# A change to a kernel

A Trainium2 kernel in Tile. Each change is traced through the code before it is run; then its result is given, and at the end why.

## The inputs

From the reference program:

~~~python
D_MODEL = 2048
BATCH = 1
SEQ = 512
DEPTH = 1
GRID_W = 64
CTX_LEN = 256
HG_WIDTH = 1024
HY_WIDTH = D_MODEL - HG_WIDTH
HG_HEAD_DIM = 128
HG_HEADS = HG_WIDTH // HG_HEAD_DIM
HG_ROW_HEADS = HG_HEADS // 2
CHUNK = 64
SHORT_CONV = 3
N_BANDS = 16
FILTER_EMB = 1 + 2 * N_BANDS
FILTER_HIDDEN = 64
FILTER_TARGET = 1e-2
FAST_DECAY_PCT = 0.3
SLOW_DECAY_PCT = 1.5
FILTER_SHIFT = 0.05
D_FF = 4 * D_MODEL
N_MOD = 6
PROJ_WIDTH = 5 * HG_WIDTH + 3 * HY_WIDTH
EPS = 1e-6
kernel_name = "hgrn2_hyena_parallel_prefix_block"
_drawn_inputs = setup_inputs
def setup_inputs(seed: int = 0) -> dict:
    key = jax.random.key(seed)
    ks = jax.random.split(key, 24)
    nrm = lambda k, shape, scale: scale * jax.random.normal(k, shape, jnp.float32)
    return {
        "x": nrm(ks[0], (BATCH, SEQ, D_MODEL), 1.0),
        "c": nrm(ks[1], (BATCH, D_MODEL), 1.0),
        "ctx": nrm(ks[2], (BATCH, CTX_LEN, D_MODEL), 1.0),
        "c_ctx": nrm(ks[3], (D_MODEL,), 1.0),
        "w_ada": nrm(ks[4], (DEPTH, D_MODEL, N_MOD * D_MODEL), 0.5 * D_MODEL ** -0.5),
        "b_ada": nrm(ks[5], (DEPTH, N_MOD * D_MODEL), 0.02),
        "norm1_g": 1.0 + nrm(ks[6], (DEPTH, D_MODEL), 0.05),
        "w_in": nrm(ks[7], (DEPTH, D_MODEL, PROJ_WIDTH), D_MODEL ** -0.5),
        "hgrn_lb_logits": nrm(ks[8], (2, DEPTH + 1, HG_WIDTH), 0.5),
        "hgrn_norm_g": 1.0 + nrm(ks[9], (DEPTH, HG_WIDTH), 0.05),
        "hy_conv_w": nrm(ks[10], (DEPTH, SHORT_CONV, 3 * HY_WIDTH), SHORT_CONV ** -0.5),
        "hy_conv_b": nrm(ks[11], (DEPTH, 3 * HY_WIDTH), 0.02),
        "flt_w1": nrm(ks[12], (DEPTH, FILTER_EMB, FILTER_HIDDEN), FILTER_EMB ** -0.5),
        "flt_b1": nrm(ks[13], (DEPTH, FILTER_HIDDEN), 0.1),
        "flt_freq": 1.0 + nrm(ks[14], (DEPTH, FILTER_HIDDEN), 0.05),
        "flt_w2": nrm(ks[15], (DEPTH, FILTER_HIDDEN, FILTER_HIDDEN), FILTER_HIDDEN ** -0.5),
        "flt_b2": nrm(ks[16], (DEPTH, FILTER_HIDDEN), 0.1),
        "flt_w3": nrm(ks[17], (DEPTH, FILTER_HIDDEN, 2 * HY_WIDTH), FILTER_HIDDEN ** -0.5),
        "hy_bias": nrm(ks[18], (DEPTH, HY_WIDTH), 0.5),
        "w_out": nrm(ks[19], (DEPTH, D_MODEL, D_MODEL), D_MODEL ** -0.5),
        "norm2_g": 1.0 + nrm(ks[20], (DEPTH, D_MODEL), 0.05),
        "w_mlp1": nrm(ks[21], (DEPTH, D_MODEL, D_FF), D_MODEL ** -0.5),
        "w_mlp2": nrm(ks[22], (DEPTH, D_FF, D_MODEL), D_FF ** -0.5),
        "final_norm_g": 1.0 + nrm(ks[23], (D_MODEL,), 0.05),
    }
def setup_inputs(seed=0):
    import zlib
    import numpy as np
    out = dict(_drawn_inputs(seed))
    spreads = {}
    factors = {'ctx': 8.0,
     'c_ctx': 8.0,
     'hgrn_norm_g': 8.0,
     'hy_conv_b': 3.914,
     'flt_freq': 4.067,
     'norm2_g': 3.552}
    for name, (base, spread) in spreads.items():
        noise = np.random.default_rng([zlib.crc32(name.encode()), seed]).standard_normal(out[name].shape)
        drawn = base * np.exp(spread * noise) if base else spread * noise
        out[name] = __import__('jax').numpy.asarray(drawn.astype(out[name].dtype))
    for name, factor in factors.items():
        out[name] = (out[name] * factor).astype(out[name].dtype)
    return out
~~~

## The kernel

This version passes the check below. Parts that the changes do not touch are left out, as marked.

~~~python
import math
import numpy as np
import concourse.bacc as _bacc
import concourse.bass as bass
from concourse import mybir
from concourse.bass_utils import run_bass_kernel_spmd
from concourse.masks import make_identity
from concourse.tile import TileContext
F32 = mybir.dt.float32
F32R = mybir.dt.float32r
BF16 = mybir.dt.bfloat16
U32 = mybir.dt.uint32
AF = mybir.ActivationFunctionType
ALU = mybir.AluOpType
P = 128
L = 512
LC = 256
D = 2048
KB = D // P
W = 1024
H = 8
DFF = 8192
CH = 64
NCH = L // CH
EPS = 1e-6
RAW, WB = 3, 3
MISC_QUEUE = "scalar"
NPRE, PRE_CTX = 2, 0
DVE_ROWS = (1, 3, 5)
FILTER_AT = {0: (0, 1, 2, 3)}
def constants():
    f = np.float32
    pos = np.arange(L, dtype=f)[:, None]
    t = pos / f(L - 1)
    bands = np.linspace(1e-4, 15, 16, dtype=f)[None, :]
    ang = bands * f(2.0 * math.pi) * pos / f(L)
    z = np.concatenate([t, np.cos(ang), -np.sin(ang)], axis=-1).astype(f)
    order = np.concatenate([np.arange(0, L, 2), np.arange(1, L, 2)])
    z_t = np.ascontiguousarray(z[order].T)
    neg_t = np.ascontiguousarray(-t[order, 0].reshape(4, P).T)
    delta = np.abs(np.linspace(math.log(1e-2) / 1.5, math.log(1e-2) / 0.3, W)).astype(f)[None]
    j = np.arange(256)[:, None].astype(np.float64)
    m = np.arange(256)[None, :].astype(np.float64)
    ae = math.pi * (2 * m + 1) * (2 * j) / 1024
    ao = math.pi * (2 * m + 1) * (2 * j + 1) / 1024
    mats = np.stack([np.cos(ae), np.cos(ao), np.sin(ae), np.sin(ao), np.cos(ae).T, np.sin(ae).T])
    mats = np.ascontiguousarray(mats.reshape(6, 2, P, 256).transpose(2, 0, 1, 3)).astype(f)
    a = np.arange(CH)
    tri = np.zeros((P, 2, P), np.uint32)
    for i in range(2):
        sl = slice(i * CH, (i + 1) * CH)
        tri[sl, 0, sl] = a[:, None] <= a[None, :]
        tri[sl, 1, sl] = a[:, None] >= a[None, :]
    return {"k_zt": z_t, "k_negt": neg_t, "k_delta": delta, "k_mats": mats, "k_tri": tri}
class Stop(Exception):
    pass
def build(nc, tc, A, out, dbg=None, stop=None):
    stack = []
    try:
        body(nc, tc, A, out, stack, dbg or {}, stop)
    except Stop:
        pass
    while stack:
        stack.pop()[1].__exit__(None, None, None)
def body(nc, tc, A, out, stack, dbg, stop):
    act, vec, pe, dma = nc.scalar, nc.vector, nc.tensor, nc.sync.dma_start
    mdma = getattr(nc, MISC_QUEUE).dma_start
    right = "right"
    tt = lambda o, x, y, op: vec.tensor_tensor(out=o, in0=x, in1=y, op=op)
    def pool(name, bufs=1, **kw):
        p = tc.tile_pool(name=name, bufs=bufs, **kw)
        t = p.__enter__()
        stack.append((name, p))
        return t
    def close(name):
        i = next(i for i, (n, _) in enumerate(stack) if n == name)
        stack.pop(i)[1].__exit__(None, None, None)
    def dump(name, ap):
        if name in dbg:
            dma(dbg[name], ap)
    def check(name):
        if stop == name:
            raise Stop
    w_ada, w_in, w_out = A["w_ada"][0], A["w_in"][0], A["w_out"][0]
    w1, w2 = A["w_mlp1"][0], A["w_mlp2"][0]
    GP = pool("G")
    PS = pool("PS", space=bass.MemoryType.PSUM)
    DR = pool("DR", space=bass.MemoryType.DRAM)
    def bank(i):
        return PS.tile([P, 512], F32, tag=f"b{i}", name=f"bank{i}")
    mixs = [DR.tile([P, 512], F32, name=f"mixs{i}") for i in range(16)]
    kscr = [DR.tile([P, 4 * 512], F32, name=f"kscr{i}") for i in range(4)]
    qscr = [DR.tile([P, 512], F32, name=f"qscr{i}") for i in range(NPRE)]
    gscr = [DR.tile([P, 512], F32, name=f"gscr{i}") for i in range(NPRE)]
    grow = DR.tile([2, D], F32, name="grow")
    ident = GP.tile([P, P], F32, name="ident")
    make_identity(nc, ident)
    ones = GP.tile([P, P], F32, name="ones")
    vec.memset(ones, 1.0)
    eps = GP.tile([P, 1], F32, name="eps")
    vec.memset(eps, EPS)
    MP = pool("M", side=right)
    mat = MP.tile([P, 2, 4, 2, 256], F32R, name="mat")
    AP_ = pool("A")
    WP = pool("W")
    HP = pool("H", side=right)
    def wraw():
        return WP.tile([P, 1024], F32, tag="raw", bufs=RAW, name="raw")
    def wsplit(raw, n=1024):
        hi = WP.tile([P, 1024], F32R, tag="whi", bufs=WB, name="whi")
        lo = WP.tile([P, 1024], F32R, tag="wlo", bufs=WB, name="wlo")
        act.copy(hi[:, :n], raw[:, :n])
        tt(lo[:, :n], raw[:, :n], hi[:, :n].bitcast(F32), ALU.subtract)
        return hi, lo
    class Stream:
        def __init__(self, items, la=RAW, sa=WB - 1):
            self.items, self.la, self.sa, self.side = items, la, sa, None
            self.raw, self.sp, self.nl, self.ns, self.n = {}, {}, 0, 0, 0
        def advance(self):
            while self.nl < min(len(self.items), self.n + self.la + 1):
                t = wraw()
                ap = self.items[self.nl]
                dma(t.rearrange("p (k n) -> p k n", n=ap.shape[1]), ap.rearrange("(k p) n -> p k n", p=P))
                self.raw[self.nl] = t
                self.nl += 1
            while self.ns < min(self.nl, self.n + self.sa + 1):
                self.sp[self.ns] = wsplit(self.raw.pop(self.ns))
                self.ns += 1
        def get(self):
            self.advance()
            hi, lo = self.sp.pop(self.n)
            n = self.items[self.n].shape[1]
            self.n += 1
            if self.side:
                self.side()
            return (t.rearrange("p (k n) -> p k n", n=n) for t in (hi, lo))
    class Side:
        def __init__(self, tasks, total):
            self.tasks, self.rate, self.due = list(tasks), len(tasks) / total, 0.0
        def __call__(self):
            self.due += self.rate
            while self.due >= 1.0 and self.tasks:
                self.tasks.pop(0)()
                self.due -= 1.0
        def flush(self):
            while self.tasks:
                self.tasks.pop(0)()
    def mm3(ps, wh, wl, xh, xl, start, stop_):
        pe.matmul(ps, wh, xh, start=start, stop=False, skip_group_check=True)
        pe.matmul(ps, wh, xl, start=False, stop=False, skip_group_check=True)
        pe.matmul(ps, wl, xh, start=False, stop=stop_, skip_group_check=True)
    def rsqrt_small(v, scale, pl, tag, add=EPS):
        n = v.shape[1]
        m = pl.tile([P, n], F32, tag=tag + "rm", name=tag + "rm")
        q = pl.tile([P, n], F32, tag=tag + "rq", name=tag + "rq")
        vec.tensor_scalar(out=m, in0=v, scalar1=scale, scalar2=add, op0=ALU.mult, op1=ALU.add)
        act.activation(out=v, in_=m, func=AF.Sqrt)
        vec.reciprocal(v, v)
        tt(q, v, v, ALU.mult)
        tt(q, q, m, ALU.mult)
        vec.tensor_scalar(out=q, in0=q, scalar1=-0.5, scalar2=1.5, op0=ALU.mult, op1=ALU.add)
        tt(v, v, q, ALU.mult)
    def make_u(u, xp, t, scale, bias):
        act.activation(out=t, in_=xp, func=AF.Identity, scale=scale, bias=bias)
        act.copy(u[:, 0], t)
        tt(u[:, 1], t, u[:, 0].bitcast(F32), ALU.subtract)
    c16 = HP.tile([P, 2, 16], F32, name="c16")
    dma(c16[:, 0], A["c"][0].rearrange("(p k) -> p k", k=16))
    dma(c16[:, 1], A["c_ctx"].rearrange("(p k) -> p k", k=16))
    sil = GP.tile([P, 16, 2], F32, name="sil")
    sig = HP.tile([P, 2, 16], F32, name="sig")
    act.activation(out=sig, in_=c16, func=AF.Sigmoid)
    for i in range(2):
        tt(sil[:, :, i], sig[:, i], c16[:, i], ALU.mult)
    def ada_view(k0, nk, c0, n):
        return w_ada.rearrange("(p k) n -> p k n", k=16)[:, k0:k0 + nk, c0:c0 + n]
    ring = [("wa", HP, 2), ("raw", WP, RAW), ("whi", WP, WB), ("wlo", WP, WB)]
    slots = [(t, p, n) for t, p, n in ring for _ in range(n)]
    nslot = [0]
    def load_wa(p):
        r = []
        for i in range(8):
            t, pl, n = slots[nslot[0] % len(slots)]
            nslot[0] += 1
            wa = pl.tile([P, 2, 2, 256], F32, tag=t, bufs=n, name="wa")
            for j in range(2):
                dma(wa[:, :, j, :], ada_view(i * 2, 2, j * D + p * 256, 256))
            r.append(wa)
        return r
    was = {0: load_wa(0)}
    def rows_to_cols(name, parts):
        n = sum(p.shape[0] for p in parts)
        st = HP.tile([P, P], F32, tag="vst", bufs=2, name="vst")
        r = 0
        for ap in parts:
            dma(st[r:r + ap.shape[0], :], ap)
            r += ap.shape[0]
        ps = bank(7)
        pe.transpose(ps[:, 0:n], st[0:n, :], ident[0:n, 0:n])
        t = GP.tile([P, n], F32, name=name)
        vec.tensor_copy(out=t, in_=ps[:, 0:n])
        return t
    rw = lambda ap: ap.rearrange("(r p) -> r p", p=P)
    v1 = rows_to_cols("v1", [rw(A["b_ada"][0]), rw(A["norm1_g"][0]), rw(A["norm2_g"][0])])
    bada, g1n, g2n = v1[:, 0:96], v1[:, 96:112], v1[:, 112:128]
    xs = []
    ss = HP.tile([P, 4], F32, name="ss")
    for i in range(4):
        t = HP.tile([P, D], F32, tag=f"x{i}", name=f"x{i}")
        dma(t, A["x"][0][i * P:(i + 1) * P, :])
        xs.append(t)
    for i in range(4):
        jk = AP_.tile([P, D], BF16, tag=f"A{8 + i}", name="junk")
        act.activation(out=jk, in_=xs[i], func=AF.Square, accum_out=ss[:, i:i + 1])
    rsqrt_small(ss, 1.0 / D, HP, "x")
    for i in range(4):
        act.activation(out=xs[i], in_=xs[i], func=AF.Copy, scale=ss[:, i:i + 1])
    MAGIC = 1.5 * 2.0 ** 23
    C1 = 6.28125
    C2 = 2.0 * math.pi - 6.28125
    PI = float(np.float32(3.1415925))
    rnf = GP.tile([P, 8], F32, name="rnf")
    flt = {}
    def ga(shape=(P, 512)):
        return WP.tile(list(shape), F32, tag="ga", bufs=3, name="ga")
    def gacc(shape=(P, 512)):
        return WP.tile(list(shape), F32, tag="gacc", bufs=1, name="gacc")
    def load_mat(dst, j, i):
        m = ga()
        mdma(m, A["k_mats"][:, i].rearrange("p a b -> p (a b)"))
        h_, l_ = (dst[:, s, j].rearrange("p a b -> p (a b)") for s in range(2))
        act.copy(h_, m)
        tt(l_, m, h_.bitcast(F32), ALU.subtract)
    def filter_mlp():
        zt = ga((33, 512))
        mdma(zt, A["k_zt"])
        fw1 = HP.tile([33, 64], F32, name="fw1")
        mdma(fw1, A["flt_w1"][0])
        fw2 = HP.tile([64, 64], F32, name="fw2")
        mdma(fw2, A["flt_w2"][0])
        fv = HP.tile([64, 3], F32, name="fv")
        for i, n in enumerate(("flt_b1", "flt_b2", "flt_freq")):
            mdma(fv[:, i:i + 1], A[n][0].rearrange("(p o) -> p o", o=1))
        negt = HP.tile([P, 4], F32, name="negt")
        mdma(negt, A["k_negt"])
        def sine_layer(w, rhs, bias, h):
            ps = bank(5)
            pe.matmul(ps[0:64, :], w, rhs, start=True, stop=True)
            y, n = ga((64, 512)), ga((64, 512))
            vec.tensor_scalar(out=y, in0=ps[0:64, :], scalar1=bias, scalar2=fv[:, 2:3], op0=ALU.add, op1=ALU.mult)
            vec.tensor_scalar(out=n, in0=y, scalar1=1.0 / (2.0 * math.pi), scalar2=MAGIC, op0=ALU.mult, op1=ALU.add)
            vec.tensor_scalar(out=n, in0=n, scalar1=-MAGIC, scalar2=None, op0=ALU.add)
            vec.scalar_tensor_tensor(out=y, in0=n, scalar=-C1, in1=y, op0=ALU.mult, op1=ALU.add)
            vec.scalar_tensor_tensor(out=y, in0=n, scalar=-C2, in1=y, op0=ALU.mult, op1=ALU.add)
            vec.tensor_scalar(out=y, in0=y, scalar1=PI, scalar2=-PI, op0=ALU.min, op1=ALU.max)
            act.activation(out=h, in_=y, func=AF.Sin)
            return h
        h1 = sine_layer(fw1, zt, fv[:, 0:1], gacc((64, 512)))
        h2 = sine_layer(fw2, h1, fv[:, 1:2], HP.tile([64, 512], F32, name="h2"))
        w3 = []
        for j in range(2):
            t = AP_.tile([64, 2, 2, 256], F32, tag=f"A{14 + j}", name="w3")
            for s in range(2):
                mdma(t[:, :, s], A["flt_w3"][0][:, s * W + j * 512:s * W + j * 512 + 512].rearrange("p (g c) -> p g c", g=2))
            w3.append(t)
        dl = AP_.tile([P, W], F32, tag="A13", name="dl")
        mdma(dl, A["k_delta"].broadcast_to([P, W]))
        flt.update(h2=h2, negt=negt, w3=w3, dl=dl)
    def forward(banks, q, ut):
        ps = bank(banks[q])
        for m in range(2):
            for jt in range(2):
                ms = slice(m * P, (m + 1) * P)
                mm3(ps[:, m * 256:(m + 1) * 256], mat[:, 0, q, jt, ms], mat[:, 1, q, jt, ms],
                    ut[:, jt, 0], ut[:, jt, 1], m == 0 and jt == 0, jt == 1)
        return ps
    def filter_group(g):
        c0 = g * 256
        w3, dl = flt["w3"][g // 2][:, g % 2], flt["dl"][:, c0:c0 + 256]
        hbr = HP.tile([1, 2, 256], F32, tag="hbr", name="hbr")
        mdma(hbr[:, 0], A["hy_bias"][:, c0:c0 + 256])
        fs, sq = [], []
        for par in range(2):
            f = HP.tile([P, 2, 2, 256], F32, tag=f"ff{par}", name="ff")
            for jt in range(2):
                i = 2 * par + jt
                ps = bank(4 + i)
                pe.matmul(ps, flt["h2"][:, i * P:(i + 1) * P], w3.rearrange("p a b -> p (a b)"), start=True, stop=True)
                e = ga((P, 256))
                act.activation(out=e, in_=dl, func=AF.Exp, scale=flt["negt"][:, i:i + 1])
                vec.scalar_tensor_tensor(out=f[:, jt], in0=e.unsqueeze(1).broadcast_to([P, 2, 256]), scalar=0.05,
                                         in1=ps.rearrange("p (s c) -> p s c", s=2), op0=ALU.add, op1=ALU.mult)
            if par == 0:
                vec.memset(f[0:1, 0, 1, :], 0.0)
            s2 = HP.tile([P, 2, 512], F32, tag=f"fs{par}", name="fsq")
            act.activation(out=s2, in_=f.rearrange("p j s c -> p j (s c)"), func=AF.Square)
            fs.append(f)
            sq.append(s2)
        tt(sq[0], sq[0], sq[1], ALU.add)
        ps = bank(5)
        for jt in range(2):
            pe.matmul(ps[0:2, :], ones[:, 0:2], sq[0][:, jt], start=jt == 0, stop=jt == 1)
        sr = HP.tile([1, 256], F32, tag="sr", name="sr")
        act.copy(sr, ps[0:1, 256:512])
        tt(sr, ps[0:1, 0:256], sr, ALU.add)
        ps = bank(6)
        for b in range(2):
            pe.matmul(ps[:, 2 * b:2 * b + 2], sr[0:1, b * P:(b + 1) * P], ones[0:1, 0:2], start=True, stop=True)
        vec.tensor_copy(out=rnf[:, 2 * g:2 * g + 2], in_=ps[:, 0:4].rearrange("p (b t) -> p b t", t=2)[:, :, 0])
        act.activation(out=hbr[:, 1], in_=sr, func=AF.Sqrt)
        tt(hbr[:, 0], hbr[:, 0], hbr[:, 1], ALU.mult)
        tt(fs[0][0:1, 0, 0, :], fs[0][0:1, 0, 0, :], hbr[:, 0], ALU.add)
        kv = kscr[g].rearrange("p (a b) -> p a b", a=4)
        sc = 1.0 / 512
        for s, op in ((0, ALU.add), (1, ALU.subtract)):
            tl = []
            for par in range(2):
                d_ = HP.tile([P, 2, 2, 256], F32R, tag=f"fs{par}", name="fsd")
                t = gacc((P, 2, 256))
                tt(t, fs[par][:, :, 0], fs[par][:, :, 1], op)
                act.copy(d_[:, :, 0], t)
                tt(d_[:, :, 1], t, d_[:, :, 0].bitcast(F32), ALU.subtract)
                tl.append(d_)
            bs = ga()
            act.activation(out=bs, in_=forward((4, 5, 6, 7), 2 * s + 1, tl[1]), func=AF.Copy, scale=sc)
            a = forward((4, 5, 6, 7), 2 * s, tl[0])
            kt = HP.tile([P, 2, 512], F32, tag="fk", name="kt")
            vec.scalar_tensor_tensor(out=kt[:, 0], in0=a, scalar=sc, in1=bs, op0=ALU.mult, op1=ALU.add)
            vec.scalar_tensor_tensor(out=kt[:, 1], in0=a, scalar=sc if s == 0 else -sc, in1=bs, op0=ALU.mult,
                                     op1=ALU.subtract if s == 0 else ALU.add)
            mdma(kv[:, s::2], kt)
    sh1 = GP.tile([P, KB], F32, name="sh1")
    gn1 = GP.tile([P, KB], F32, name="gn1")
    csh = GP.tile([P, KB], F32, name="csh")
    cgn = GP.tile([P, KB], F32, name="cgn")
    pick = HP.tile([P, 3], F32, name="pick")
    vec.memset(pick, 0.0)
    vec.memset(pick[:, 1:2], 1.0)
    uT = []
    def mod_pair(p):
        w_ = was.pop(p)
        accs = [HP.tile([P, 512], F32, tag=f"acc{i}", name="acc") for i in range(2)]
        gm = bank(p % 2)
        first = True
        for i in range(8):
            for r in range(2):
                kk = 2 * i + r
                if i in DVE_ROWS:
                    w = w_[i][:, r].rearrange("p a n -> p (a n)")
                    for c in range(2):
                        s = sil[:, kk, c:c + 1]
                        if kk == 2 * DVE_ROWS[0]:
                            vec.tensor_scalar(out=accs[c], in0=w, scalar1=s, scalar2=None, op0=ALU.mult)
                        else:
                            vec.scalar_tensor_tensor(out=accs[c], in0=w, scalar=s, in1=accs[c],
                                                     op0=ALU.mult, op1=ALU.add)
                    continue
                pe.matmul(gm[0:2, :], sil[:, kk], w_[i][:, r].rearrange("p a n -> p (a n)"),
                          start=first, stop=False)
                first = False
        for c in range(2):
            pe.matmul(gm[0:2, :], pick[:, 1 - c:3 - c], accs[c], start=False, stop=c == 1)
        row = HP.tile([2, 512], F32, tag="row", name="row")
        act.copy(row, gm[0:2, :])
        gm = bank(p % 2)
        for j in range(4):
            pe.transpose(gm[:, 2 * j:2 * j + 2], row[:, j * P:(j + 1) * P], ident[0:2, 0:2])
        gv = gm[:, 0:8].rearrange("p (j t) -> p j t", t=2)
        k2 = slice(2 * p, 2 * p + 2)
        for c, (sh, gn) in enumerate(((sh1, gn1), (csh, cgn))):
            tt(sh[:, k2], gv[:, 0:2, c], bada[:, k2], ALU.add)
            tmp = HP.tile([P, 2], F32, tag="tmp2", bufs=2, name="tmp2")
            tt(tmp, gv[:, 2:4, c], bada[:, 16 + 2 * p:18 + 2 * p], ALU.add)
            vec.scalar_tensor_tensor(out=gn[:, k2], in0=tmp, scalar=1.0, in1=g1n[:, k2], op0=ALU.add, op1=ALU.mult)
    for i in range(4):
        load_mat(mat, i, i)
    filter_mlp()
    for p in range(8):
        if p + 1 < 8:
            was[p + 1] = load_wa(p + 1)
        mod_pair(p)
        for kb in (2 * p, 2 * p + 1):
            xp = bank(2 + kb % 2)
            for i in range(4):
                pe.transpose(xp[:, i * P:(i + 1) * P], xs[i][:, kb * P:(kb + 1) * P], ident)
            u = AP_.tile([P, 2, 512], F32R, tag=f"A{kb}", name=f"uT{kb}")
            make_u(u, xp, HP.tile([P, 512], F32, tag="ut", bufs=2, name="ut"),
                   gn1[:, kb:kb + 1], sh1[:, kb:kb + 1])
            uT.append(u)
        for g in FILTER_AT.get(p, ()):
            filter_group(g)
    rsqrt_small(rnf, 1.0, HP, "n", 0.0)
    v2 = rows_to_cols("v2", [rw(A["hgrn_norm_g"][0]), rw(A["hy_conv_b"][0]),
                             A["hgrn_lb_logits"].rearrange("a b (h p) -> (a b h) p", p=P)])
    gain, cb, lbl = v2[:, 0:8], v2[:, 8:32], v2[:, 32:64]
    v3 = rows_to_cols("v3", [A["hy_conv_w"][0].rearrange("j (r p) -> (j r) p", p=P)])
    cw = v3.rearrange("p (j r) -> p j r", j=3)
    lb = GP.tile([P, 2, H], F32, name="lb")
    omlb = GP.tile([P, 2, H], F32, name="omlb")
    l4 = lbl.rearrange("p (a b h) -> p a b h", a=2, b=2)
    lmx = HP.tile([P, 2, H], F32, name="lmx")
    le = HP.tile([P, 2, 2, H], F32, name="le")
    tt(lmx, l4[:, :, 0], l4[:, :, 1], ALU.max)
    for b in range(2):
        tt(le[:, :, b], l4[:, :, b], lmx, ALU.subtract)
    act.activation(out=le, in_=le, func=AF.Exp)
    tt(lmx, le[:, :, 0], le[:, :, 1], ALU.add)
    vec.reciprocal(lmx, lmx)
    tt(lb, le[:, :, 0], lmx, ALU.mult)
    vec.tensor_scalar(out=omlb, in0=lb, scalar1=-1.0, scalar2=1.0, op0=ALU.mult, op1=ALU.add)
    dump("sh1", sh1)
    dump("gn1", gn1)
    for g in range(4):
        if f"K{g}" in dbg:
            dma(dbg[f"K{g}"], kscr[g])
    check("head")
    close("H")
    def gemv(col0, fin, row):
        st = {}
        def task(i):
            def run():
                g = ga()
                dma(g, ada_view(i, 1, col0, 512)[:, 0])
                if i == 0:
                    st["acc"] = gacc()
# ... lines 426 to 443 left out
    def mod_vec(name, six, norm=None):
        v = GP.tile([P, KB], F32, name=name)
        tasks = []
        for q in range(4):
            sl = slice(4 * q, 4 * q + 4)
            def fin(ps, sl=sl):
                tt(v[:, sl], ps, bada[:, six * 16 + sl.start:six * 16 + sl.stop], ALU.add)
                if norm is not None:
                    vec.scalar_tensor_tensor(out=v[:, sl], in0=v[:, sl], scalar=1.0, in1=norm[:, sl],
                                             op0=ALU.add, op1=ALU.mult)
            tasks += gemv(six * D + q * 512, fin, False)
        return v, tasks
    def mod_row(r, six):
        tasks = []
        for q in range(4):
            c0 = six * D + q * 512
            def fin(ps, c0=c0, q=q):
                b = ga((1, 512))
                mdma(b, A["b_ada"][:, c0:c0 + 512])
                tt(b, ps, b, ALU.add)
                mdma(grow[r:r + 1, q * 512:(q + 1) * 512], b)
            tasks += gemv(c0, fin, True)
        return tasks
    sh2, t3 = mod_vec("sh2", 3)
    gn2, t4 = mod_vec("gn2", 4, g2n)
    gem_lat = mod_row(0, 2) + t3 + t4 + mod_row(1, 5)
    def half_cols(w, c0, halves=(0, 1)):
        return [w[hf * W:(hf + 1) * W, c0:c0 + P] for hf in halves]
    def pairs(w, rows, c0):
        return [w[r:r + 256, c0:c0 + 512] for r in rows]
    items = []
    for g in range(4):
        for n in range(6):
            items += half_cols(w_in, (5 + n // 2) * W + (2 * g + n % 2) * P)
    n_hy = len(items)
    for h in range(NPRE):
        for part in (0, 4):
            items += half_cols(w_in, part * W + h * P)
    n_pre = len(items) - n_hy
    for h in range(H):
        for part in (1, 2, 3) + ((0, 4) if h >= NPRE else ()):
            items += half_cols(w_in, part * W + h * P)
    n_hg = len(items) - n_hy - n_pre
    y_rows, a_rows = range(W, D, 256), range(0, W, 256)
# ... lines 488 to 490 left out
    for c in range(8):
        for f in (2 * c, 2 * c + 1):
            items += pairs(w1, range(0, D, 256), f * 512)
        for rep in range(1 if c < 7 else 2):
            for ng in range(4):
                items += pairs(w2, range(c * W, (c + 1) * W, 256), ng * 512)
    S = Stream(items)
    def project(ps, rhs):
        for hf in range(2):
            hi, lo = S.get()
            for k in range(8):
                kb = hf * 8 + k
                mm3(ps, hi[:, k], lo[:, k], rhs[kb][:, 0], rhs[kb][:, 1], kb == 0, kb == KB - 1)
    YP = pool("Y", side=right)
    def yt(tag, shape=(P, 512), dt=F32, bufs=1):
        return YP.tile(list(shape), dt, tag=tag, bufs=bufs, name=tag)
    def conv(ps, blk, tag, bufs):
        o = yt(tag, bufs=bufs)
        act.activation(out=o, in_=ps, func=AF.Identity, scale=cw[:, 1, blk:blk + 1], bias=cb[:, blk:blk + 1])
        vec.scalar_tensor_tensor(out=o[:, 1:], in0=ps[:, :511], scalar=cw[:, 0, blk:blk + 1], in1=o[:, 1:],
                                 op0=ALU.mult, op1=ALU.add)
        vec.scalar_tensor_tensor(out=o[:, :511], in0=ps[:, 1:], scalar=cw[:, 2, blk:blk + 1], in1=o[:, :511],
                                 op0=ALU.mult, op1=ALU.add)
        return o
    def hy_evac(g, n, ps, cv, ueo):
        typ, b = n // 2, n % 2
        blk = 2 * g + b
        cv.append(conv(ps, typ * 8 + blk, ("vc", "x1c", "x0c")[typ], (2, 2, 4)[typ]))
        if typ != 1:
            return
        u = cv[b]
        tt(u, u, cv[n], ALU.mult)
        ps = bank(7)
        for par in range(2):
            for jt in range(2):
                i = 2 * par + jt
                o0 = jt * 256 + par
                pe.transpose(ps[:, i * P:(i + 1) * P], u[:, o0:o0 + 255:2], ident)
        pv = ps.rearrange("p (a j c) -> p a j c", a=2, j=2)
        sl = slice(b * P, (b + 1) * P)
        for par, d_ in enumerate(ueo):
            act.copy(d_[:, :, 0, sl], pv[:, par])
            tt(d_[:, :, 1, sl], pv[:, par], d_[:, :, 0, sl].bitcast(F32), ALU.subtract)
        dump(f"u{blk}", u)
    S.side = Side(gem_lat, len(items) - 8 * 4 - 8 * 32 - 16 - 8)
    mati = YP.tile([P, 2, 2, 2, 256], F32R, name="mati")
    for i in range(2):
        load_mat(mati, i, 4 + i)
    nb = 0
    for g in range(4):
        cv = []
        ueo = yt("ue", (P, 2, 2, 256), F32R), yt("uo", (P, 2, 2, 256), F32R)
        for n in range(6):
            ps = bank(nb % 3)
            nb += 1
            project(ps, uT)
            hy_evac(g, n, ps, cv, ueo)
        kt = yt("K", (P, 4, 512))
        mdma(kt.rearrange("p a b -> p (a b)"), kscr[g])
        a, b, c, d = (forward((3, 4, 5, 6), q, ueo[q % 2]) for q in range(4))
        bs, ds = yt("bs"), yt("ds")
        act.copy(bs, b)
        act.copy(ds, d)
        ur, urp, us, usp = (yt(t) for t in ("ur", "urp", "us", "usp"))
        tt(ur, a, bs, ALU.add)
        tt(urp, a, bs, ALU.subtract)
        tt(us, c, ds, ALU.add)
        tt(usp, ds, c, ALU.subtract)
        q1, q1p, q2 = (yt(t) for t in ("q1", "q1p", "q2"))
        def cmul(r, s, kr, ti, o):
            tt(o, r, kr, ALU.mult)
            tt(q2, s, ti, ALU.mult)
            tt(o, o, q2, ALU.subtract)
            tt(r, r, ti, ALU.mult)
            tt(s, s, kr, ALU.mult)
            tt(r, r, s, ALU.add)
        cmul(ur, us, kt[:, 0], kt[:, 1], q1)
        cmul(urp, usp, kt[:, 2], kt[:, 3], q1p)
        pq = []
        for i, (o, x, y, op) in enumerate(((bs, q1, q1p, ALU.add), (ds, ur, urp, ALU.subtract),
                                           (us, q1, q1p, ALU.subtract), (usp, ur, urp, ALU.add))):
            tt(o, x, y, op)
            t = yt(f"pq{i}", (P, 2, 512), F32R)
            act.copy(t[:, 0], o)
            tt(t[:, 1], o, t[:, 0].bitcast(F32), ALU.subtract)
            pq.append(t)
        for b in range(2):
            ps = bank(3 + b)
            first = True
            for par in range(2):
                o = ps[:, par * 256:(par + 1) * 256]
                for cs in range(2):
                    wt = pq[2 * par + cs]
                    mt, mi = (mati, cs) if par == 0 else (mat, 2 * cs + 1)
                    for m in range(2):
                        sl = slice(m * 256 + b * P, m * 256 + (b + 1) * P)
                        mm3(o, wt[:, 0, sl], wt[:, 1, sl], mt[:, 0, mi, m], mt[:, 1, mi, m],
                            first, cs == 1 and m == 1)
                        first = False
            blk = 2 * g + b
            x0 = cv[4 + b].rearrange("p (j a) -> p a j", a=2)
            vec.scalar_tensor_tensor(out=x0, in0=ps.rearrange("p (a j) -> p a j", a=2), scalar=rnf[:, blk:blk + 1],
                                     in1=x0, op0=ALU.mult, op1=ALU.mult)
            mdma(mixs[8 + blk], cv[4 + b])
            dump(f"y{blk}", cv[4 + b])
    check("hyena")
    close("Y")
    close("M")
    QP = pool("Q", side=right)
    def qt_(tag, shape=(P, 512), dt=F32, bufs=1):
        return QP.tile(list(shape), dt, tag=tag, bufs=bufs, name=tag)
    uc = [qt_(f"uc{kb}", (P, 2, LC), F32R) for kb in range(KB)]
    msk = qt_("msk", (P, 513))
    vec.memset(msk, 1.0)
    vec.memset(msk[:, 0:513:CH], 0.0)
    tri = qt_("tri", (P, 2, P), U32)
    mdma(tri, A["k_tri"])
    stm = [qt_(f"stm{i}") for i in range(2)]
    for t in stm:
        vec.memset(t, 0.0)
    nbank = [0]
    def lat_bank():
        nbank[0] += 1
        return bank(nbank[0] % 2)
    def view(ap, h):
        return ap.rearrange("p (r c) -> p c r", r=8) if h >= H // 2 else ap
    def pview(ap, h):
        return ap.rearrange("p (c r) -> p c r", r=8) if h >= H // 2 else ap
    def query(h):
        ps = lat_bank()
        project(ps, uT)
        q_ = qt_("q")
        act.copy(pview(q_, h), view(ps, h))
        return q_
    def gate(h):
        ps = lat_bank()
        project(ps, uT)
        gs = qt_("gs")
        act.activation(out=gs, in_=ps, func=AF.Sigmoid)
        tt(gs, gs, ps, ALU.mult)
        return gs
# ... lines 632 to 657 left out
    def project2(ps, pc):
        for hf in range(2):
            hi, lo = S.get()
            for k in range(10):
                kb = hf * 8 + k
                if k < 8:
                    mm3(ps, hi[:, k], lo[:, k], uT[kb][:, 0], uT[kb][:, 1], kb == 0, kb == KB - 1)
                if k >= 2:
                    mm3(pc, hi[:, k - 2], lo[:, k - 2], uc[kb - 2][:, 0], uc[kb - 2][:, 1], kb == 2, kb == KB + 1)
    ones_ctx = ones[:, 0:1].broadcast_to([P, LC - 1])
    mix = {}
    def head(h):
# ... lines 670 to 713 left out
        ps, pc = lat_bank(), bank(2)
# ... lines 715 to 719 left out
        def to_tokens(src, tag, n, eng):
            tp = bank(7)
            for i in range(n):
                pe.transpose(tp[:, i * P:(i + 1) * P], src(i), ident)
            t = qt_(tag, (P, n, P))
            eng(t.rearrange("p n e -> p (n e)"), tp[:, 0:n * P])
            return t
# ... lines 727 to 797 left out
        vec.scalar_tensor_tensor(out=rs_, in0=o, scalar=gain[:, h:h + 1], in1=rs_, op0=ALU.mult, op1=ALU.mult)
# ... lines 799 to 808 left out
        mix[h] = AP_.tile([P, 2, 512], F32R, tag=f"A{h}", name=f"mix{h}")
# ... lines 810 to 817 left out
    YM = pool("YM", side=right)
    RP = pool("R", side=right)
    EP = pool("E", side=right)
    for kb in list(range(8, 16)) + list(range(H - 1)):
        r = EP.tile([P, 512], F32, tag="mx", bufs=3, name="mx")
        mdma(r, mixs[kb])
        pl, tg = (YM, f"ym{kb}") if kb >= 8 else (AP_, f"A{kb}")
        t = pl.tile([P, 2, 512], F32R, tag=tg, name=f"mix{kb}")
# ... lines 826 to 829 left out
    for i in range(4):
        t = RP.tile([P, D], F32, tag=f"x1_{i}", name=f"x1_{i}")
        mdma(t, A["x"][0][i * P:(i + 1) * P, :])
        x1.append(t)
    gr = RP.tile([P, D], F32, tag="gr", name="g1row")
    mdma(gr, grow[0:1, :].broadcast_to([P, D]))
    ss2 = RP.tile([P, 4, 4], F32, name="ss2")
    def residual(pl, ps, i, ng, ssq):
        sl = slice(ng * 512, (ng + 1) * 512)
        t = pl.tile([P, 512], F32, tag="t", bufs=2, name="t")
        tt(t, ps, gr[:, sl], ALU.mult)
        tt(x1[i][:, sl], x1[i][:, sl], t, ALU.add)
        if ssq is not None:
            jk = pl.tile([P, 512], BF16, tag="jk", name="jk")
            act.activation(out=jk, in_=x1[i][:, sl], func=AF.Square, accum_out=ssq[:, i, ng:ng + 1])
    def rstd(pl, v, n, tag):
        for w in (2, 1):
            tt(v[:, :, 0:w], v[:, :, 0:w], v[:, :, w:2 * w], ALU.add)
        r = pl.tile([P, n], F32, tag=tag, name=tag)
        vec.tensor_copy(out=r, in_=v[:, :, 0])
        rsqrt_small(r, 1.0 / D, pl, tag)
        return r
# ... lines 852 to 871 left out
    for kb in range(KB):
        if kb % 4 == 0:
            xn = []
            for i in range(4):
                t = EP.tile([P, 512], F32, tag=f"xn{i}", name="xn")
# ... lines 877 to 879 left out
        xp = bank(4 + kb % 4)
        for i in range(4):
            pe.transpose(xp[:, i * P:(i + 1) * P], xn[i][:, (kb % 4) * P:(kb % 4 + 1) * P], ident)
        u = AP_.tile([P, 2, 512], F32R, tag=f"A{kb}", name=f"u2_{kb}")
        make_u(u, xp, EP.tile([P, 512], F32, tag="mx", bufs=3, name="u2t"), gn2[:, kb:kb + 1], sh2[:, kb:kb + 1])
# ... lines 885 to 891 left out
    FP = pool("F", side=right)
    gr = RP.tile([P, D], F32, tag="gr", name="g2row")
    mdma(gr, grow[1:2, :].broadcast_to([P, D]))
    fr = FP.tile([P, D], F32, name="fnrow")
    mdma(fr, A["final_norm_g"].rearrange("(o n) -> o n", o=1).broadcast_to([P, D]))
    ss3 = FP.tile([P, 4, 4], F32, name="ss3")
    hh, grp = [None] * 8, 0
    def final(i0):
        r = rstd(FP, ss3[:, i0:i0 + 2], 2, f"r3{i0}")
        for ng in range(4):
            for i in range(2):
                sl = slice(ng * 512, (ng + 1) * 512)
                t = x1[i0 + i][:, sl]
                vec.scalar_tensor_tensor(out=t, in0=t, scalar=r[:, i:i + 1], in1=fr[:, sl], op0=ALU.mult, op1=ALU.mult)
                dma(out[0, (i0 + i) * P:(i0 + i + 1) * P, sl], t)
    for c in range(8):
        for half in range(2):
# ... lines 909 to 917 left out
            for f in range(4):
                i = 4 * half + f
                r = FP.tile([P, 512], F32, tag="r", bufs=2, name="r")
                act.activation(out=r, in_=psb[f], func=AF.Relu)
                tt(r, r, r, ALU.mult)
                t = YM.tile([P, 2, 512], F32R, tag=f"ym{8 + i}", name=f"h{i}")
# ... lines 924 to 945 left out
def kernel(**inputs):
# ... lines 947 to 949 left out
    aps = {k: nc.dram_tensor(f"{k}_dram", a.shape, mybir.dt.from_np(a.dtype), kind="ExternalInput").ap()
           for k, a in arrays.items()}
    out = nc.dram_tensor("out_0_dram", [1, L, D], F32, kind="ExternalOutput").ap()
# ... lines 953 to 959 left out
~~~

## The check

Each version is built for the chip and then run in the instruction-level simulator with its race detector on. The run must end, and the outputs must be finite and agree with the reference within bounds. A version can fail by a data race, a semaphore race, a deadlock, NaN or inf, wrong values, a read of memory that it has not written, or a refusal by the build. The simulator fills memory that was never written with NaN and refuses most reads of bytes that still belong to an earlier tile. Tile gives a tile its slot at its first write; tiles of one tag take their slots in the order in which the code first writes them, while other ready work may be reordered; a deadlock over slots is found when the kernel is built.

## Change 1, to the kernel above

~~~diff
--- before.py
+++ after.py
@@ -26,7 +26,6 @@
 RAW, WB = 3, 3
 MISC_QUEUE = "scalar"
 NPRE, PRE_CTX = 2, 0
-DVE_ROWS = (1, 3, 5)
 FILTER_AT = {0: (0, 1, 2, 3)}
 def constants():
     f = np.float32
@@ -106,11 +105,11 @@
     HP = pool("H", side=right)
     def wraw():
         return WP.tile([P, 1024], F32, tag="raw", bufs=RAW, name="raw")
-    def wsplit(raw, n=1024):
+    def wsplit(raw):
         hi = WP.tile([P, 1024], F32R, tag="whi", bufs=WB, name="whi")
         lo = WP.tile([P, 1024], F32R, tag="wlo", bufs=WB, name="wlo")
-        act.copy(hi[:, :n], raw[:, :n])
-        tt(lo[:, :n], raw[:, :n], hi[:, :n].bitcast(F32), ALU.subtract)
+        act.copy(hi, raw)
+        tt(lo, raw, hi.bitcast(F32), ALU.subtract)
         return hi, lo
     class Stream:
         def __init__(self, items, la=RAW, sa=WB - 1):
@@ -167,7 +166,8 @@
     c16 = HP.tile([P, 2, 16], F32, name="c16")
     dma(c16[:, 0], A["c"][0].rearrange("(p k) -> p k", k=16))
     dma(c16[:, 1], A["c_ctx"].rearrange("(p k) -> p k", k=16))
-    sil = GP.tile([P, 16, 2], F32, name="sil")
+    sil = GP.tile([P, 16, 32], F32, name="sil")
+    vec.memset(sil, 0.0)
     sig = HP.tile([P, 2, 16], F32, name="sig")
     act.activation(out=sig, in_=c16, func=AF.Sigmoid)
     for i in range(2):
@@ -175,7 +175,7 @@
     def ada_view(k0, nk, c0, n):
         return w_ada.rearrange("(p k) n -> p k n", k=16)[:, k0:k0 + nk, c0:c0 + n]
     ring = [("wa", HP, 2), ("raw", WP, RAW), ("whi", WP, WB), ("wlo", WP, WB)]
-    slots = [(t, p, n) for t, p, n in ring for _ in range(n)]
+    slots = [(t, p, n) for t, p, n in ring for _ in range(min(n, 2))]
     nslot = [0]
     def load_wa(p):
         r = []
@@ -187,7 +187,14 @@
                 dma(wa[:, :, j, :], ada_view(i * 2, 2, j * D + p * 256, 256))
             r.append(wa)
         return r
-    was = {0: load_wa(0)}
+    def load_k(p):
+        raw = wraw()
+        rv = raw.rearrange("p (k n) -> p k n", k=2)
+        r = slice(2 * p * P, (2 * p + 2) * P)
+        for o, c0, n in ((0, 5 * W, 256), (256, 6 * W, P)):
+            dma(rv[:, :, o:o + n], w_in[r, c0:c0 + n].rearrange("(k p) n -> p k n", p=P))
+        return raw
+    was, wks = {0: load_wa(0)}, {}
     def rows_to_cols(name, parts):
         n = sum(p.shape[0] for p in parts)
         st = HP.tile([P, P], F32, tag="vst", bufs=2, name="vst")
@@ -195,7 +202,7 @@
         for ap in parts:
             dma(st[r:r + ap.shape[0], :], ap)
             r += ap.shape[0]
-        ps = bank(7)
+        ps = bank(1)
         pe.transpose(ps[:, 0:n], st[0:n, :], ident[0:n, 0:n])
         t = GP.tile([P, n], F32, name=name)
         vec.tensor_copy(out=t, in_=ps[:, 0:n])
@@ -244,7 +251,7 @@
         negt = HP.tile([P, 4], F32, name="negt")
         mdma(negt, A["k_negt"])
         def sine_layer(w, rhs, bias, h):
-            ps = bank(5)
+            ps = bank(2)
             pe.matmul(ps[0:64, :], w, rhs, start=True, stop=True)
             y, n = ga((64, 512)), ga((64, 512))
             vec.tensor_scalar(out=y, in0=ps[0:64, :], scalar1=bias, scalar2=fv[:, 2:3], op0=ALU.add, op1=ALU.mult)
@@ -277,14 +284,12 @@
     def filter_group(g):
         c0 = g * 256
         w3, dl = flt["w3"][g // 2][:, g % 2], flt["dl"][:, c0:c0 + 256]
-        hbr = HP.tile([1, 2, 256], F32, tag="hbr", name="hbr")
-        mdma(hbr[:, 0], A["hy_bias"][:, c0:c0 + 256])
         fs, sq = [], []
         for par in range(2):
             f = HP.tile([P, 2, 2, 256], F32, tag=f"ff{par}", name="ff")
             for jt in range(2):
                 i = 2 * par + jt
-                ps = bank(4 + i)
+                ps = bank(2 + i % 3)
                 pe.matmul(ps, flt["h2"][:, i * P:(i + 1) * P], w3.rearrange("p a b -> p (a b)"), start=True, stop=True)
                 e = ga((P, 256))
                 act.activation(out=e, in_=dl, func=AF.Exp, scale=flt["negt"][:, i:i + 1])
@@ -297,19 +302,16 @@
             fs.append(f)
             sq.append(s2)
         tt(sq[0], sq[0], sq[1], ALU.add)
-        ps = bank(5)
+        ps = bank(3)
         for jt in range(2):
             pe.matmul(ps[0:2, :], ones[:, 0:2], sq[0][:, jt], start=jt == 0, stop=jt == 1)
         sr = HP.tile([1, 256], F32, tag="sr", name="sr")
         act.copy(sr, ps[0:1, 256:512])
         tt(sr, ps[0:1, 0:256], sr, ALU.add)
-        ps = bank(6)
+        ps = bank(4)
         for b in range(2):
             pe.matmul(ps[:, 2 * b:2 * b + 2], sr[0:1, b * P:(b + 1) * P], ones[0:1, 0:2], start=True, stop=True)
         vec.tensor_copy(out=rnf[:, 2 * g:2 * g + 2], in_=ps[:, 0:4].rearrange("p (b t) -> p b t", t=2)[:, :, 0])
-        act.activation(out=hbr[:, 1], in_=sr, func=AF.Sqrt)
-        tt(hbr[:, 0], hbr[:, 0], hbr[:, 1], ALU.mult)
-        tt(fs[0][0:1, 0, 0, :], fs[0][0:1, 0, 0, :], hbr[:, 0], ALU.add)
         kv = kscr[g].rearrange("p (a b) -> p a b", a=4)
         sc = 1.0 / 512
         for s, op in ((0, ALU.add), (1, ALU.subtract)):
@@ -322,8 +324,8 @@
                 tt(d_[:, :, 1], t, d_[:, :, 0].bitcast(F32), ALU.subtract)
                 tl.append(d_)
             bs = ga()
-            act.activation(out=bs, in_=forward((4, 5, 6, 7), 2 * s + 1, tl[1]), func=AF.Copy, scale=sc)
-            a = forward((4, 5, 6, 7), 2 * s, tl[0])
+            act.activation(out=bs, in_=forward((2, 3, 4, 2), 2 * s + 1, tl[1]), func=AF.Copy, scale=sc)
+            a = forward((2, 3, 4, 2), 2 * s, tl[0])
             kt = HP.tile([P, 2, 512], F32, tag="fk", name="kt")
             vec.scalar_tensor_tensor(out=kt[:, 0], in0=a, scalar=sc, in1=bs, op0=ALU.mult, op1=ALU.add)
             vec.scalar_tensor_tensor(out=kt[:, 1], in0=a, scalar=sc if s == 0 else -sc, in1=bs, op0=ALU.mult,
@@ -333,38 +335,23 @@
     gn1 = GP.tile([P, KB], F32, name="gn1")
     csh = GP.tile([P, KB], F32, name="csh")
     cgn = GP.tile([P, KB], F32, name="cgn")
-    pick = HP.tile([P, 3], F32, name="pick")
-    vec.memset(pick, 0.0)
-    vec.memset(pick[:, 1:2], 1.0)
+    pick = HP.tile([P, 2], F32, name="pick")
+    vec.tensor_copy(out=pick, in_=ident[:, 0:2])
+    for j in range(1, 4):
+        tt(pick, pick, ident[:, 32 * j:32 * j + 2], ALU.add)
     uT = []
     def mod_pair(p):
         w_ = was.pop(p)
-        accs = [HP.tile([P, 512], F32, tag=f"acc{i}", name="acc") for i in range(2)]
-        gm = bank(p % 2)
-        first = True
-        for i in range(8):
-            for r in range(2):
-                kk = 2 * i + r
-                if i in DVE_ROWS:
-                    w = w_[i][:, r].rearrange("p a n -> p (a n)")
-                    for c in range(2):
-                        s = sil[:, kk, c:c + 1]
-                        if kk == 2 * DVE_ROWS[0]:
-                            vec.tensor_scalar(out=accs[c], in0=w, scalar1=s, scalar2=None, op0=ALU.mult)
-                        else:
-                            vec.scalar_tensor_tensor(out=accs[c], in0=w, scalar=s, in1=accs[c],
-                                                     op0=ALU.mult, op1=ALU.add)
-                    continue
-                pe.matmul(gm[0:2, :], sil[:, kk], w_[i][:, r].rearrange("p a n -> p (a n)"),
-                          start=first, stop=False)
-                first = False
-        for c in range(2):
-            pe.matmul(gm[0:2, :], pick[:, 1 - c:3 - c], accs[c], start=False, stop=c == 1)
-        row = HP.tile([2, 512], F32, tag="row", name="row")
-        act.copy(row, gm[0:2, :])
-        gm = bank(p % 2)
+        gm = bank(0)
+        for kk in range(16):
+            j = kk % 4
+            pe.matmul(gm[32 * j:32 * j + 32, :], sil[:, kk], w_[kk // 2][:, kk % 2].rearrange("p a n -> p (a n)"),
+                      start=kk < 4, stop=kk >= 12, skip_group_check=True)
+        row = HP.tile([P, 512], F32, tag="row", name="row")
+        act.copy(row, gm)
+        gm = bank(0)
         for j in range(4):
-            pe.transpose(gm[:, 2 * j:2 * j + 2], row[:, j * P:(j + 1) * P], ident[0:2, 0:2])
+            pe.matmul(gm[:, 2 * j:2 * j + 2], row[:, j * P:(j + 1) * P], pick, start=True, stop=True)
         gv = gm[:, 0:8].rearrange("p (j t) -> p j t", t=2)
         k2 = slice(2 * p, 2 * p + 2)
         for c, (sh, gn) in enumerate(((sh1, gn1), (csh, cgn))):
@@ -375,26 +362,35 @@
     for i in range(4):
         load_mat(mat, i, i)
     filter_mlp()
+    kacc = [bank(5 + i) for i in range(3)]
+    wks[0] = load_k(0)
     for p in range(8):
         if p + 1 < 8:
             was[p + 1] = load_wa(p + 1)
+            wks[p + 1] = load_k(p + 1)
         mod_pair(p)
         for kb in (2 * p, 2 * p + 1):
-            xp = bank(2 + kb % 2)
+            xp = bank(1)
             for i in range(4):
                 pe.transpose(xp[:, i * P:(i + 1) * P], xs[i][:, kb * P:(kb + 1) * P], ident)
             u = AP_.tile([P, 2, 512], F32R, tag=f"A{kb}", name=f"uT{kb}")
             make_u(u, xp, HP.tile([P, 512], F32, tag="ut", bufs=2, name="ut"),
                    gn1[:, kb:kb + 1], sh1[:, kb:kb + 1])
             uT.append(u)
+        hi, lo = (t.rearrange("p (k n) -> p k n", k=2) for t in wsplit(wks.pop(p)))
+        for k in range(2):
+            kb = 2 * p + k
+            for i in range(3):
+                sl = slice(i * P, (i + 1) * P)
+                mm3(kacc[i], hi[:, k, sl], lo[:, k, sl], uT[kb][:, 0], uT[kb][:, 1], kb == 0, kb == KB - 1)
         for g in FILTER_AT.get(p, ()):
             filter_group(g)
     rsqrt_small(rnf, 1.0, HP, "n", 0.0)
     v2 = rows_to_cols("v2", [rw(A["hgrn_norm_g"][0]), rw(A["hy_conv_b"][0]),
                              A["hgrn_lb_logits"].rearrange("a b (h p) -> (a b h) p", p=P)])
     gain, cb, lbl = v2[:, 0:8], v2[:, 8:32], v2[:, 32:64]
-    v3 = rows_to_cols("v3", [A["hy_conv_w"][0].rearrange("j (r p) -> (j r) p", p=P)])
-    cw = v3.rearrange("p (j r) -> p j r", j=3)
+    v3 = rows_to_cols("v3", [A["hy_conv_w"][0].rearrange("j (r p) -> (j r) p", p=P), rw(A["hy_bias"][0])])
+    cw, hb = v3[:, 0:72].rearrange("p (j r) -> p j r", j=3), v3[:, 72:80]
     lb = GP.tile([P, 2, H], F32, name="lb")
     omlb = GP.tile([P, 2, H], F32, name="omlb")
     l4 = lbl.rearrange("p (a b h) -> p a b h", a=2, b=2)
@@ -473,7 +469,7 @@
         return [w[r:r + 256, c0:c0 + 512] for r in rows]
     items = []
     for g in range(4):
-        for n in range(6):
+        for n in range(3 if g == 0 else 0, 6):
             items += half_cols(w_in, (5 + n // 2) * W + (2 * g + n % 2) * P)
     n_hy = len(items)
     for h in range(NPRE):
@@ -515,7 +511,7 @@
     def hy_evac(g, n, ps, cv, ueo):
         typ, b = n // 2, n % 2
         blk = 2 * g + b
-        cv.append(conv(ps, typ * 8 + blk, ("vc", "x1c", "x0c")[typ], (2, 2, 4)[typ]))
+        cv.append(conv(ps, typ * 8 + blk, ("vc", "x1c", "x0c")[typ], (4, 2, 4)[typ]))
         if typ != 1:
             return
         u = cv[b]
@@ -532,6 +528,7 @@
             act.copy(d_[:, :, 0, sl], pv[:, par])
             tt(d_[:, :, 1, sl], pv[:, par], d_[:, :, 0, sl].bitcast(F32), ALU.subtract)
         dump(f"u{blk}", u)
+        act.activation(out=u, in_=u, func=AF.Copy, scale=hb[:, blk:blk + 1])
     S.side = Side(gem_lat, len(items) - 8 * 4 - 8 * 32 - 16 - 8)
     mati = YP.tile([P, 2, 2, 2, 256], F32R, name="mati")
     for i in range(2):
@@ -541,9 +538,12 @@
         cv = []
         ueo = yt("ue", (P, 2, 2, 256), F32R), yt("uo", (P, 2, 2, 256), F32R)
         for n in range(6):
-            ps = bank(nb % 3)
-            nb += 1
-            project(ps, uT)
+            if g == 0 and n < 3:
+                ps = kacc[n]
+            else:
+                ps = bank(nb % 3)
+                nb += 1
+                project(ps, uT)
             hy_evac(g, n, ps, cv, ueo)
         kt = yt("K", (P, 4, 512))
         mdma(kt.rearrange("p a b -> p (a b)"), kscr[g])
@@ -588,9 +588,10 @@
                             first, cs == 1 and m == 1)
                         first = False
             blk = 2 * g + b
-            x0 = cv[4 + b].rearrange("p (j a) -> p a j", a=2)
-            vec.scalar_tensor_tensor(out=x0, in0=ps.rearrange("p (a j) -> p a j", a=2), scalar=rnf[:, blk:blk + 1],
-                                     in1=x0, op0=ALU.mult, op1=ALU.mult)
+            u = cv[b].rearrange("p (j a) -> p a j", a=2)
+            vec.scalar_tensor_tensor(out=u, in0=ps.rearrange("p (a j) -> p a j", a=2), scalar=rnf[:, blk:blk + 1],
+                                     in1=u, op0=ALU.mult, op1=ALU.add)
+            tt(cv[4 + b], cv[4 + b], cv[b], ALU.mult)
             mdma(mixs[8 + blk], cv[4 + b])
             dump(f"y{blk}", cv[4 + b])
     check("hyena")
~~~

### Trace

1. The diff, in order.
 - `DVE_ROWS` is deleted.
 - `wsplit` loses `n` and works on full [P,1024] tiles (tags raw, whi, wlo).
 - `sil` grows to [P,16,32] and gets a memset.
 - `slots` takes `min(n, 2)` slots per tag.
 - `load_k` is new: a `raw` tile and two DMAs of `w_in` per pair.
 - `rows_to_cols` moves from bank 7 to 1, and `sine_layer` from 5 to 2.
 - `filter_group` loses `hbr`, uses banks 2, 3, 4, and calls `forward((2, 3, 4, 2), ...)`.
 - `pick` becomes [P,2], built from `ident`. `mod_pair` uses four 32-row groups of bank 0.
 - `kacc` takes banks 5, 6, 7. The `p` loop adds a `wsplit` and 18 matmuls. `xp` moves to bank 1.
 - `v3` has 80 columns, and `hb` is new.
 - Items for g=0, n<3 are dropped, and those three outputs come from `kacc`.
 - `vc` gets 4 buffers, `u` is scaled by `hb`, and the final combine changes.

2. `DVE_ROWS` had its readers in the old `mod_pair` only, and that body is replaced. No printed use remains.

3. `wsplit` on Stream tiles: `half_cols` items are 1024 rows × 128 columns, so k=8, n=128 fills 1024 columns. `pairs` items are 256 × 512, so k=2, n=512 fills 1024. Full-width `act.copy(hi, raw)` reads only written bytes there.

4. `wsplit` on `load_k` tiles: does the tile get all 1024 columns? `rv = raw.rearrange("p (k n) -> p k n", k=2)` gives n=512. The loop `((0, 5 * W, 256), (256, 6 * W, P))` writes `rv[:, :, 0:256]` and `rv[:, :, 256:384]`. Columns 384:512 and 896:1024 of `raw` have no writer: 256 columns × 4 bytes, 1024 bytes on each partition. At p=0, `wsplit(wks.pop(p))` runs `act.copy(hi, raw)` and then `tt(lo, raw, hi.bitcast(F32), ALU.subtract)`, and both read all 1024 columns. No memset on the tile precedes this.

5. What lies in those bytes? Tag `raw` has 3 slots. `load_wa(0)` takes two (ring order wa, wa, raw, raw, whi, whi, wlo, wlo), so `wks[0]` is the third `raw` tile written and takes a slot that nothing has used; the bytes are the simulator's NaN fill. At p=1 to 7, whichever slot the tile reuses, the two gaps hold either the fill or bytes of an earlier tile. Neither is a legitimate read. The later matmuls use `sl` up to 384 only, so the gap columns never reach `kacc`. The arithmetic stays clean, but the read itself remains in the program on every trip.

6. Can slot order deadlock over raw/whi/wlo? Order in `whi`: two of was[0], two of was[1], split 0, two of was[2], split 1. Three slots: was[1]'s second and split 0 take the slots freed by `mod_pair(0)`, and was[2]'s take slots freed by `mod_pair(1)` or split 0's matmuls. In `raw`, `wks[1]` waits at most for split 0. Each waiter needs only earlier work, through p=7, where nothing more is loaded. No cycle forms.

7. `sil`: the memset to 0 covers 32 columns, then columns 0 and 1 are overwritten per row. In `mod_pair`, kk=0..3 start groups at partitions 0, 32, 64, 96; kk=4..11 accumulate, and kk=12..15 stop. The Trainium skill (PSUM) states that `first_mm` clears per bank × quadrant, so the four groups stay apart. `act.copy(row, gm)` reads 128 written partitions.

8. `pick`: `ident[:, 32j:32j+2]` summed over j=0..3 puts a 1 at row 32j+c, column c. `matmul(gm[:, 2j:2j+2], row slice, pick)` contracts 128 partitions, adds the four partial rows and transposes them to [P,2]. Each is a complete group in its own columns, so the clearing of bits by a later start harms no open sum.

9. Banks in the head: 0 for `mod_pair`, 1 for `xp` and `rows_to_cols`, 2 to 4 for the filter, 5 to 7 for `kacc`. `forward` with s=0 uses bank 3 then 2; with s=1 bank 2 then 4; each result is read before its tag is reused. No printed head user of banks 5 to 7 remains while `kacc` is open, and `mm3` starts only at kb=0.

10. `kacc` in the first `hyena` group: n=0 reads bank 5, n=1 bank 6, n=2 bank 7. `hy_evac` at n=2 then takes `bank(7)` for transposes after `conv` has read `kacc[2]`. `forward((3, 4, 5, 6), ...)` comes after n=5. The columns match: 5W, 5W+128, 6W. The dropped items number six halves of g=0, and `project` is skipped for the same three. The `gemv` body is partly left out, so its bank is not known, but side tasks in the `hyena` groups run from `S.get`, which is first called at n=3.

11. The bias: `v3` has 72+8=80 rows, below 128, and `hb` is `v3[:, 72:80]`. The old code added bias × norm to tap 0 and scaled by `rnf`; the new one adds `hb`·u after scaling by `rnf`, which is the same sum. `u` is scaled in place after the transposes read it. The products `ps*rnf + u`, then times x0, have legal operands with one PSUM input.

12. Space in the Y phase, bytes per partition: A 65536, W 45056, M 16384, Y 79872 (with `vc` at 8192), printed G tiles 4736. The sum is 211584 against about 212,800 usable (about 208 KiB by the Trainium skill's SBUF page). It fits by about 1,200, with any G tiles in omitted lines unknown. The H phase loses `hbr` and the accumulators.

13. Forecast: the unwritten quarter of each `load_k` tile, read by the now full-width `wsplit` at p=0, is certain on every schedule and comes before any later concern. The gap values themselves do not reach the outputs, so the expected failure is the read of unwritten memory rather than NaN in a result. The thin space margin in step 12 is only a possibility.

Verdict before the run: it reads memory that it has not written, or goes out of bounds (chance of passing: 6 in 100).

### Result

The version read memory that it had not written, or went out of bounds.

~~~text
RuntimeError: Attempt to read data for sbuf tensor raw_254 (id: 58) accessed memory that's partially uninitialized
~~~

## Trying a fix

Step 4 found this fault: `raw_254` is a `raw` tile from `load_k`, and the partially uninitialized bytes are its columns 384:512 and 896:1024. The repair packs two rows of 384 columns and lets `wsplit` read 768, with no filler writes.

~~~diff
--- before.py
+++ after.py
@@ -106,9 +106,9 @@
     def wraw():
         return WP.tile([P, 1024], F32, tag="raw", bufs=RAW, name="raw")
-    def wsplit(raw):
+    def wsplit(raw, n=1024):
         hi = WP.tile([P, 1024], F32R, tag="whi", bufs=WB, name="whi")
         lo = WP.tile([P, 1024], F32R, tag="wlo", bufs=WB, name="wlo")
-        act.copy(hi, raw)
-        tt(lo, raw, hi.bitcast(F32), ALU.subtract)
+        act.copy(hi[:, :n], raw[:, :n])
+        tt(lo[:, :n], raw[:, :n], hi[:, :n].bitcast(F32), ALU.subtract)
         return hi, lo
     class Stream:
@@ -190,5 +190,5 @@
     def load_k(p):
         raw = wraw()
-        rv = raw.rearrange("p (k n) -> p k n", k=2)
+        rv = raw[:, :768].rearrange("p (k n) -> p k n", k=2)
         r = slice(2 * p * P, (2 * p + 2) * P)
         for o, c0, n in ((0, 5 * W, 256), (256, 6 * W, P)):
@@ -378,5 +378,5 @@
                    gn1[:, kb:kb + 1], sh1[:, kb:kb + 1])
             uT.append(u)
-        hi, lo = (t.rearrange("p (k n) -> p k n", k=2) for t in wsplit(wks.pop(p)))
+        hi, lo = (t[:, :768].rearrange("p (k n) -> p k n", k=2) for t in wsplit(wks.pop(p), 768))
         for k in range(2):
             kb = 2 * p + k
~~~

The DMAs write 2 × (256 + 128) = 768 columns, `wsplit` reads and writes the same 768, and the matmul slices end at 384 in each row. Stream tiles keep the default of 1024. Tile sizes, tags and slot order stay as built, so the space total does not move. The failing version reached the simulator, which counts against a slot deadlock. What remains is a hidden fault in later code, such as the left-out `gemv` lines with the wider `sil`. Chance of passing: 88 in 100.

The patched version passed the check.

The pass confirms the packed 768-column layout and the rest of the change in the simulator; the patched version was not run on a chip. The patch cures the fault: `wsplit` now reads only columns that the two DMAs of `load_k` write. It adds no order and no filler write, and takes back only the removal of `n` from `wsplit`. Whether the left-out `gemv` lines suit the wider `sil` was named as a guess, and the pass shows no fault there.

## Why change 1 failed

The rule comes from the check: a copy or subtract that reads SBUF bytes never written is refused, whether or not a result uses them. The original kernel calls `wsplit` in print only from Stream, whose printed items fill all 1024 columns. Narrowing the read alone would still have met the gap at 384:512.

A chip would not be harmed: the gap columns pass only elementwise into the same columns of `hi` and `lo`, and `sl` ends at 384.

The trace in hindsight. Step 4 decided it, and step 5 supplied the slot history that fits the message. The recount confirms 18 matmuls per trip and 211584 of about 212,800 bytes in step 12. The patched version keeps those tile sizes and that margin, so its pass settles the space doubt and the slot order of step 6 at the build, and the banks of steps 9 and 10 in the simulator. Step 3 did not see the left-out items, and step 10 left the bank of `gemv` open for the same reason.

To carry over. When a helper that reads a whole fixed-size tile gets a new caller, add up the columns that the caller's DMAs write, through the rearranged view, and compare them with the columns read, even if later matmuls ignore the rest.
